# A change to a kernel

A Trainium2 kernel in Tile. Each change is traced through the code before it is run; then its result is given, and at the end why.

## The inputs

From the reference program:

~~~python
D_MODEL = 1024
BATCH = 1
SEQ = 256
DEPTH = 1
DEC_BATCH = 8
DEC_SEQ = 4
PAST_LEN = 2048
PAGE_SIZE = 128
D_CONV = D_MODEL // 2
CONV_WIDTH = 31
D_SSM = D_MODEL // 2
SSM_GROUP = 16
SSM_GROUPS = D_SSM // SSM_GROUP
SSM_STATE = 64
N_EXPERTS = 32
TOP_K = 4
D_FF = D_MODEL
SWIGLU_LIMIT = 7.0
SWIGLU_ALPHA = 1.702
DT_MIN = 1e-3
DT_MAX = 1e-1
LN_EPS = 1e-5
DN_ALPHA = (2 * DEPTH) ** 0.25
DN_BETA = (8 * DEPTH) ** -0.25
IN_COLS = 2 * D_CONV + D_SSM + 2 * D_MODEL
kernel_name = "gated_conv_s5_moe_decoder_step"
_first_inputs = setup_inputs
_narrow_inputs = setup_inputs
~~~

The reference program's inputs, by name, type and shape:

~~~text
x_prompt: float32 [1, 256, 1024]
x_sample: float32 [8, 4, 1024]
state_conv: float32 [1, 8, 30, 512]
state_ssm_re: float32 [1, 8, 32, 64]
state_ssm_im: float32 [1, 8, 32, 64]
c_prompt: float32 [1, 1024]
c_sample: float32 [8, 1024]
w_ada: float32 [1, 1024, 6144]
b_ada: float32 [1, 6144]
w_in: float32 [1, 1024, 3584]
b_in: float32 [1, 3584]
w_dw: float32 [1, 31, 512]
b_dw: float32 [1, 512]
conv_ln_g: float32 [1, 512]
conv_ln_b: float32 [1, 512]
w_pw: float32 [1, 512, 1024]
b_pw: float32 [1, 1024]
lam_re: float32 [1, 32, 64]
lam_im: float32 [1, 32, 64]
log_dt: float32 [1, 32]
b_re: float32 [1, 32, 64, 16]
b_im: float32 [1, 32, 64, 16]
c_re: float32 [1, 32, 16, 64]
c_im: float32 [1, 32, 16, 64]
d_skip: float32 [1, 32, 16]
w_sv: float32 [1, 512, 1024]
b_sv: float32 [1, 1024]
w_sg: float32 [1, 512, 1024]
b_sg: float32 [1, 1024]
w_out: float32 [1, 1024, 1024]
b_out: float32 [1, 1024]
ln1_g: float32 [1, 1024]
ln1_b: float32 [1, 1024]
w_router: float32 [1, 1024, 32]
b_router: float32 [1, 32]
w1: float32 [1, 32, 1024, 2048]
b1: float32 [1, 32, 2048]
w2: float32 [1, 32, 1024, 1024]
b2: float32 [1, 32, 1024]
ln2_g: float32 [1, 1024]
ln2_b: float32 [1, 1024]
~~~

## The kernel

This version passes the check below. Parts that the changes do not touch are left out, as marked.

~~~python
import concourse.bass as bass
from concourse import mybir
F32 = mybir.dt.float32
I32 = mybir.dt.int32
U32 = mybir.dt.uint32
BF16 = mybir.dt.bfloat16
F32R = mybir.dt.float32r
AF = mybir.ActivationFunctionType
ALU = mybir.AluOpType
PSUM = bass.MemoryType.PSUM
P = 128
LEAD, KEEP = 2, 4
ON = {"B00": "V", "B01": "V", "B20": "V", "B21": "V", "B31": "V", "C10": "V", "C11": "V", "C20": "V", "C21": "V", "C30":
      "V", "C31": "V", "C40": "V", "C41": "V", "H2": "G", "L11": "V", "M0": "G", "M1": "G", "M2": "G", "R00": "V", "R01": "G",
      "R11": "G", "R21": "G", "R31": "G", "T00": "V", "T01": "A", "T02": "V", "T03": "A", "T10": "V", "T11": "A", "T20": "V",
      "T21": "A", "T30": "V", "T32": "V", "U01": "A", "U02": "V", "U03": "V", "U11": "A", "U12": "V", "U22": "V", "U23": "V",
      "U30": "G", "U32": "V", "W0": "V", "W2": "V", "W4": "V", "a0": "G", "a2": "G", "b01": "V", "b02": "V", "b03": "V", "b11":
      "V", "b20": "V", "b21": "V", "b22": "V", "b23": "V", "b30": "G", "b32": "G", "b33": "V", "g2": "G", "l2": "G", "l5": "G",
      "l6": "G", "m5": "V", "m7": "V", "n31": "G", "n33": "G", "n51": "G", "o0": "V", "o2": "V", "o3": "V", "o6": "V", "o7": "V",
      "p2": "G", "p6": "G", "pw4": "V", "q10": "G", "q11": "G", "q12": "G", "q15": "G", "q2": "G", "q5": "G", "q9": "G", "s1":
      "G", "sg2": "G", "sv0": "G", "x0": "V", "x1": "V", "x2": "V", "x3": "V", "y00": "A", "y10": "A", "y12": "A", "y21": "V",
      "y22": "A", "y31": "V", "z0": "V", "z1": "V", "z2": "V", "z3": "V", "z4": "V", "z6": "V"}
ORDER = """C3 w0 C2 C0 W0 C1 s0 s1 w1 W1 s2 w2 W2 s3 U0 g0 U1 U3 U2 w3 m t C4 a0 D3 W3 S0 r m D1 S1 S2 L0 D1 R0 L1 R1 m m g1 R2 a1 T m
# ... lines 24 to 27 left out
MED = {"hh0": 0, "mg0": 0, "hh1": 1, "mg1": 1, "cb": 2, "mgh0": 2, "cs": 3, "mgh1": 3, "bb": 4, "H0": 4, "ge": 4, "sq": 4,
       "vh": 4, "xsq0": 4, "H1": 5, "yh": 5, "xa0": 5, "zs": 6, "rs": 6, "xa1": 6, "U": 7, "sv2": 7,
       "xsq1": 7, "b1m": 2, "v": 8, "hm0": 8, "scr": 7, "r4": 9, "yx": 9, "hm1": 9}
SBUF = 212 * 1024 - 4352
MAGIC = 12582912.0
TWO_PI = 6.283185
ALPHA = 2.0 ** 0.25
EPS = 1e-5
ENG = mybir.EngineType
NE = 32
NB = 9
TAIL = 0
NONE = 512
class Mem:
    def __init__(self, nc, size):
        nc.alloc_sbuf_tensor("sbuf", (P, size // 4), F32, side="right")
        self.nc, self.base, self.size, self.n = nc, nc.sbuf_top, size, 0
    def at(self, off, shape, dt, name):
        self.n += 1
        return self.nc.alloc_sbuf_tensor_at(f"{name}.{self.n}", list(shape), dt, offset=self.base + off)[:]
class Region:
    def __init__(self, mem, lo, hi):
        self.mem, self.lo, self.hi, self.tags = mem, lo, hi, {}
    def take(self, size):
        o = self.lo
        self.lo += -(-size // 32) * 32
        assert self.lo <= self.hi, (self.lo, self.hi)
        return o
    def reserve(self, tag, size, bufs=1):
        if tag not in self.tags:
            self.tags[tag] = [self.take(size) for _ in range(bufs)]
        return self.tags[tag]
    def tile(self, shape, dt, name, tag=None, bufs=1):
        size = 2 if dt == BF16 else 4
        for n in shape[1:]:
            size *= n
        o = self.reserve(tag or name, size, bufs)
        o.append(o.pop(0))
        return self.mem.at(o[-1], shape, dt, name)
class Slots:
    def __init__(self, mem, offs, words):
        self.mem, self.ready, self.words, self.held = mem, list(offs), words, {}
    def get(self, name, at=0):
        assert self.ready and name not in self.held, (name, list(self.held))
        self.held[name] = self.ready.pop(self.ready.index(at) if at else 0)
        return self.view(name, name)
    def view(self, name, new, lo=0, n=None):
        return self.mem.at(self.held[name] + 4 * lo, (P, n or self.words), F32, new)
    def free(self, *names):
        self.ready += [self.held.pop(n) for n in names]
def front(tc, A, O, cst, wr, mo, ms, fp, pm, hp, hl, h2, h2d, cm, posm, cnt, modd, rsc, b1h):
# ... lines 79 to 82 left out
    def psum(name, bufs=4, tag="mm"):
        return pm.tile([P, 512], F32, tag=tag, bufs=bufs, name=name)
    def tr(name):
        return psum(name, 3, "tr")
    def small(shape, name, dt=F32, r=fp):
        return r.tile(shape, dt, name)
    o = fp.take(2240)
    early, late = (Region(fp.mem, o, o + 2240) for _ in range(2))
    def med(name, shape=(4, 288), low=None):
        n = 1
        for d in shape:
            n *= d
        t = (ms.view(name, low) if low else ms.get(name, mo[MED[name]]))[:, 0:n]
        if len(shape) == 2:
            return t.rearrange("p (a b) -> p a b", a=shape[0])
        return t.rearrange("p (a b c) -> p a b c", a=shape[0], b=shape[1])
    def part(name, new, i, n):
        return ms.view(name, f"{new}{i}", 288 * n * i, 288 * n).rearrange("p (a b) -> p a b", a=n)
    def h512(name):
        return fp.tile([P, 512], F32, tag="sg", bufs=2, name=name)
    def split(x, hi, lo, e=nc.vector):
        nc.scalar.copy(hi.bitcast(F32R), x)
        e.tensor_tensor(lo.bitcast(F32R), x, hi, op=ALU.subtract)
    def on(key, least="V"):
        return {"V": V, "G": g, "A": nc.scalar}[ON.get(key, least)]
    def cp(key, out, in_, least="A"):
        e = on(key, least)
        (e.copy if e is nc.scalar else e.tensor_copy)(out, in_)
    def wsplit(name, x, half, k, e):
        hi = fp.tile([P, 1024], F32, tag="hi", bufs=3, name=f"{name}h{half}")
        lo = wr.view(name, f"{name}l{half}", 1024 * half, 1024)
        split(x[:, 1024 * half:1024 * half + 1024], hi, lo, e)
        return [y.rearrange("p (k n) -> p k n", k=k) for y in (hi, lo)]
    def mm3(out, w, x, ks=None, late=False):
        n = len(w)
        for k in ks or range(n):
            (wh, wl), (xh, xl) = ([a.bitcast(F32R) for a in p] for p in (w[k], x[k]))
            nc.tensor.matmul(out, wh, xh, start=k == 0, stop=False)
            nc.tensor.matmul(out, wh, xl, start=False, stop=False)
            if not late:
                nc.tensor.matmul(out, wl, xh, start=False, stop=k == n - 1)
        for k in range(n) if late else ():
            nc.tensor.matmul(out, w[k][1].bitcast(F32R), x[k][0].bitcast(F32R), start=False, stop=k == n - 1)
    def tp(out, in_):
        n = in_.shape[0]
        nc.tensor.transpose(out, in_, ident[0:n, 0:n])
    q = nc.scalar
    g = nc.gpsimd
    V = nc.vector
# ... lines 132 to 135 left out
    def load_ada0(k):
        wada.append(slot(f"wada0_{k}"))
        nc.sync.dma_start(wada[k], A["w_ada"][0, k * P:(k + 1) * P, 0:2048])
# ... lines 139 to 159 left out
    def vcol(n, j):
        return vt[:, off[n] + j:off[n] + j + 1]
    def vcols(n, k=8):
        return vt[:, off[n]:off[n] + k]
# ... lines 164 to 170 left out
    def mod_k(ps, k, w):
        for c in range(4):
            nc.tensor.matmul(ps[32 * c:32 * c + 32, :], cT[:, k, :], w[:, c * 512:c * 512 + 512],
                             start=k == 0, stop=k == 7, tile_position=(0, 32 * c))
    def mod_end(gi, m):
        pt = tr(f"tm{gi}")
        for i in range(4):
            tp(pt[:, i * P:i * P + P], m[:, i * P:i * P + P])
        o = small([P, 16, 9], f"md{gi}")
        tt(o.rearrange("p (c i) s -> p c i s", c=4), pt.rearrange("p (i c s) -> p c i s", i=4, c=4)[:, :, :, 0:9],
           vt[:, 16 * gi:16 * gi + 16].rearrange("p (c i) -> p c i", c=4).unsqueeze(3).to_broadcast([P, 4, 4, 9]), op=ALU.add)
        return o
# ... lines 183 to 199 left out
    def frac(x, tmp):
        V.tensor_scalar(tmp, x, MAGIC, None, op0=ALU.add)
        V.tensor_scalar(tmp, tmp, MAGIC, None, op0=ALU.subtract)
        tt(x, x, tmp, op=ALU.subtract)
# ... lines 204 to 237 left out
    def bc16(x):
        return x.unsqueeze(2).to_broadcast([P, 16, 16])
# ... lines 240 to 245 left out
    Q = [slot("Qre").rearrange("p (a s c) -> p a s c", a=16, s=4),
# ... lines 247 to 257 left out
    G = ((slice(0, 64), slice(0, 16)), (slice(64, 128), slice(16, 32)))
# ... lines 259 to 280 left out
    H = [med(f"H{i}", (16, 73)) for i in range(2)]
# ... lines 282 to 284 left out
    W = [slot(f"W{i}").rearrange("p (a q) -> p a q", a=16) for i in range(2)]
    def w_tr(n, ps):
        i, j = n // 4, n % 4
        for a in range(4):
            tp(ps[:, a * P:a * P + P], Q[i][:, 4 * j + a].rearrange("p s c -> p (s c)"))
        return n, ps
    def w_out(n, ps):
        i, j = n // 4, n % 4
        cp(f"W{n}", W[i][:, 4 * j:4 * j + 4], ps.rearrange("p (a q) -> p a q", a=4))
# ... lines 294 to 315 left out
    def weights():
        for nm in ORDER:
# ... lines 318 to 323 left out
            elif s == "q":
                yield nm, "w_in", 6 + j // 2, j % 2, 8
            elif s == "o" and j % 2 == 0:
                for n in ("sg", "sv"):
                    yield f"{n}{j}", f"w_{n}", j // 4, j // 2 % 2, 4
            elif s == "p" and j in (0, 2, 4, 6):
                yield f"pw{j}", "w_pw", j // 4, j // 2 % 2, 4
        for j in range(8):
            yield f"o{j}", "w_out", j // 2, j % 2, 8
    loads, nw, seen, md_n = [], 0, set(), 0
    for nm in ORDER:
        if nm == "m" and md_n % 9 < 8:
            loads.append((nw, 1, "w_ada", 8 + md_n // 9 * 8 + md_n % 9))
        md_n += nm == "m"
# ... lines 338 to 340 left out
    for i, (nm, n, b, *_) in enumerate(halves):
        if (n, b) not in seen:
            seen.add((n, b))
            loads.append((i - LEAD, 0, n, b))
# ... lines 345 to 347 left out
    def pump(n=None, b=None):
        while loads and (len(wr.ready) > KEEP or n and (n, b) not in loaded):
            m, i = loads.pop(0)
            t = loaded[m, i] = slot(f"{m}{i}")
            nc.sync.dma_start(t, A[m][i] if m != "w_ada" else A[m][0, i % 8 * P:(i % 8 + 1) * P, i // 8 * 2048:(i // 8 + 1) * 2048])
        return loaded.get((n, b))
    ws, todo, half = {}, iter(halves), {}
    def ahead(n=1):
        for _ in range(n):
            x = next(todo, None)
            if x:
                nm, n_, b, h, k = x
                ws[nm] = wsplit(f"{n_}{b}", pump(n_, b), h, k, on(nm, "G" if nm[0] in "po" else "V")) + [f"{n_}{b}"]
    def used(j):
        n = ws.pop(j)[2]
        half[n] = half.get(n, 0) + 1
        if half[n] == 2:
            wr.free(n)
# ... lines 366 to 369 left out
    for k in range(10):
        if k < 8:
# ... lines 372 to 375 left out
            else:
                e.tensor_scalar(x, x, md0[:, 8 + k, 0:1], md0[:, k, 0:1], op0=ALU.mult, op1=ALU.add)
        if k % 2 and k > 2:
            n = (k - 3) // 2
            split(hp[n], hh[n // 2][:, n % 2 * 2:n % 2 * 2 + 2], hl[n], on(f"M{n}"))
# ... lines 381 to 396 left out
    def proj(nm, x=hx, ps=None, ks=None):
        ps = ps or psum(f"z{nm}")
        h, l, _ = ws[nm]
        mm3(ps[:, 0:288], [(h[:, k], l[:, k]) for k in range(8)], x, ks, nm == "s0")
        if not ks or 7 in ks:
            used(nm)
        return ps[:, 0:288]
    ahead(3)
    cb = med("cb", (4, 286))
    cs = med("cs", (4, 8, 34))
# ... lines 407 to 412 left out
    U = med("U", (16, 72))
    X = {}
    def st_s(j):
        ps = proj(f"s{j}")
        nc.scalar.activation(zs[:, j], ps, AF.Identity, bias=vcol("b_in", 8 + j))
        ahead()
    def st_w(n):
        X[f"w{n}"] = [w_tr(i, tr(f"tW{i}")) for i in (2 * n, 2 * n + 1)]
    def st_W(n):
        for x in X[f"w{n}"]:
            w_out(*x)
        if n == 3:
            wr.free("Qre", "Qim")
    def st_C(k):
        make_cl(k)
        if k == 4:
            wr.free("pb")
            ms.free("s4a", "s4b")
    def st_U(r):
        for s in range(4):
            o = U.rearrange("p (j r) n -> p r j n", r=4)[32 * s:32 * s + 32, r]
            i_ = zs.rearrange("p j (n s) -> p s j n", s=4)[32 * r:32 * r + 32, s]
            cp(f"U{r}{s}", o, i_, "G" if s % 2 else "A")
    def st_g(j):
        pg = proj(f"g{j}")
        X["sg"] = h512(f"sgl{j}")[:, 0:288]
        nc.scalar.activation(X["sg"], pg, AF.Sigmoid, bias=vcol("b_in", 4 + j))
        ahead()
    def st_a(j):
        pa, sg = proj(f"a{j}"), X["sg"]
        V.scalar_tensor_tensor(cb[:, j, 30:286], pa[:, 0:256], vcol("b_in", j), sg[:, 0:256], op0=ALU.add, op1=ALU.mult)
        V.scalar_tensor_tensor(cs[:, j, :, 30:34], pa[:, 256:288].rearrange("p (s i) -> p s i", i=4), vcol("b_in", j),
                               sg[:, 256:288].rearrange("p (s i) -> p s i", i=4), op0=ALU.add, op1=ALU.mult)
        ahead()
    def st_e(_):
        g.dma_start(O["conv_s"], cs[:, :, :, 4:34])
        g.dma_start(O["conv_p"], cb[:, :, 256:286])
    v = []
    def vt_(j):
        if not v:
            v.append(med("v"))
        return v[0][:, j, 0:256] if isinstance(j, int) else v[0][:, j, 0:256]
    def conv2(j):
        V.tensor_scalar(vt_(j), cb[:, j, 0:256], wd[:, 0, j:j + 1], vcol("b_dw", j), op0=ALU.mult, op1=ALU.add)
        yield
        for k in range(1, 31):
            V.scalar_tensor_tensor(vt_(j), cb[:, j, k:k + 256], wd[:, k, j:j + 1], vt_(j), op0=ALU.mult, op1=ALU.add)
            yield
    def conv1(j, n):
        for k in range(31):
            t = fp.tile([P, n, 256], F32, tag="tap", bufs=2, name=f"tap{k}") if k else vt_(slice(j, j + n))
            for i in range(n):
                nc.scalar.activation(t[:, i], cb[:, j + i, k:k + 256], AF.Identity, scale=wd[:, k, j + i:j + i + 1],
                                     bias=0.0 if k else vcol("b_dw", j + i))
            if k:
                g.tensor_tensor(vt_(slice(j, j + n)), vt_(slice(j, j + n)), t, op=ALU.add)
            yield
    taps = {"D": (x for j in range(2) for x in conv2(j)), "A": conv1(2, 2)}
    def st_D(n):
        for _ in range(n):
            next(taps["D"], None)
    def st_A(n):
        for _ in range(n):
            next(taps["A"], None)
    vs = small([P, 4, 8, 4], "vs")
    def st_x(i):
        w = X[f"x{i}"] = slot(f"win{i}")
        t = w[:, 0:992].rearrange("p (s i k) -> p s i k", s=8, i=4)
        c = cs[:, i]
        c = bass.AP(tensor=c.tensor, offset=c.offset, ap=[c.ap[0], [34, 8], [1, 4], [1, 31]])
        w = wd[:, :, i].unsqueeze(1).unsqueeze(1).to_broadcast([P, 8, 4, 31])
        on(f"x{i}", "G").tensor_tensor(t, c, w, op=ALU.mult)
    def st_X(i):
        t = X[f"x{i}"][:, 0:992].rearrange("p (s i k) -> p s i k", s=8, i=4)
        V.tensor_reduce(vs[:, i], t, axis=mybir.AxisListType.X, op=ALU.add)
        wr.free(f"win{i}")
    gts = {}
    def gt(j):
        j = (j + 8) % 16
        if j // 6 not in gts:
            gts[j // 6] = slot(f"gt{j // 6}")
        return gts[j // 6][:, (j % 6) * 288:(j % 6) * 288 + 288]
    def st_q(j):
        ps = proj(f"q{j}")
        nc.scalar.activation(gt(j), ps, AF.Sigmoid, bias=vcol("b_in", 12 + j))
        ahead()
        X["gates"] = X.get("gates", 0) + 1
        if X["gates"] == 16:
            ms.free("hh0", "hh1")
    def st_m(_):
        next(steps)
    ssm = small([P, 2, 16, 8], "ssm")
    def st_S(n):
# ... lines 506 to 511 left out
        S = []
        for i in range(2):
            ps = psum(f"S{a0}_{i}")
            for a in range(na):
                nc.tensor.matmul(ps[:, a * 72:a * 72 + 72], W[i][:, a0 + a], U[:, a0 + a], start=True, stop=True)
            S.append(ps[:, 0:na * 72].rearrange("p (a n) -> p a n", a=na))
        sl = slice(a0, a0 + na)
# ... lines 519 to 526 left out
    def scan(i):
        wro = X["wro"]
        V.tensor_tensor_scan(wro[:, i * 1024:i * 1024 + 1024], X["r4"], wro[:, i * 1024:i * 1024 + 1024], 0.0, op0=ALU.mult, op1=ALU.add)
    after = (slice(1, 64), slice(0, 63)), (slice(72, 73), slice(63, 64))
    def st_r(_):
        X["r4"] = med("r4", (16, 64)).rearrange("p a n -> p (a n)")
        r4v = X["r4"].rearrange("p (a n) -> p a n", a=16)
        nc.scalar.copy(r4v, mag[:, 3].unsqueeze(2).to_broadcast([P, 16, 64]))
        g.memset(r4v[:, :, 0:1], 0.0)
# ... lines 536 to 572 left out
    def st_L(i):
        clt.append(slot(f"CL{i}").rearrange("p (a k c) -> p a k c", k=4, a=16))
        g.memset(clt[i], 0.0)
        for n, (rr, cc) in enumerate(G):
            cp(f"L{i}{n}", clt[i][rr, :, :, cc], cld[i][rr])
        if i:
            wr.free("CLd")
    def st_t(_):
        X["T"] = slot("T").rearrange("p (a q) -> p a q", a=16)
        g.memset(X["T"], 0.0)
        X["dg"] = h512("dg")[0:32].rearrange("p (a c) -> p a c", a=16)
        tt(X["dg"], ident[0:32, 0:32].unsqueeze(1).to_broadcast([32, 16, 32]), dsk.unsqueeze(2).to_broadcast([32, 16, 32]), op=ALU.mult)
    def st_T(_):
        ps, T, dg = psum("T"), X["T"], X["dg"]
        pv = ps.rearrange("p (j q) -> p j q", j=4)
        for j in range(4):
            for n in range(5):
                for r in range(4):
# ... lines 591 to 594 left out
                    elif n == 2:
                        nc.tensor.matmul(o[:, 0:32], ident[0:32, 0:32], dg[:, a], start=False, stop=True, **pos)
                    else:
                        nc.tensor.matmul(o[:, 32:P], bq[:, n - 3, a], clt[n - 3][:, a, 0:3].rearrange("p k c -> p (k c)"),
# ... lines 599 to 603 left out
    def st_y(r):
# ... lines 605 to 607 left out
        for j in range(4):
            a = 4 * j + r
            nc.tensor.matmul(ps[:, j], X["T"][:, a], U[:, a], start=True, stop=False)
            for i in range(2):
                nc.tensor.matmul(ps[:, j], clt[i][:, a].rearrange("p k c -> p (k c)"), H[i][:, a, 0:72], start=False, stop=i == 1)
# ... lines 613 to 637 left out
    def proj4(nm, j, x):
        h, l, _ = ws[f"{nm}{j - j % 2}"]
        c = slice(j % 2 * P, j % 2 * P + P)
        ps = psum(f"{nm}{j}")
        mm3(ps[:, 0:288], [(h[:, k, c], l[:, k, c]) for k in range(4)], x)
        if j % 2:
            used(f"{nm}{j - 1}")
            ahead()
        return ps[:, 0:288]
    def mg(j):
        return X["mg"][j][:, 0]
# ... lines 649 to 652 left out
    def st_M(_):
        g1c, a2, b2 = md[1][:, 0:8], md[2][:, 0:8], md[1][:, 8:16]
        X.update(g1c=g1c, a2=a2, b2=b2)
        g.tensor_tensor(gb, g1c, vcols("b_out").unsqueeze(2).to_broadcast(b9), op=ALU.mult)
        g.tensor_scalar(a2, a2, 1.0, None, op0=ALU.add)
        g.tensor_tensor(t9, a2, vcols("ln1_b").unsqueeze(2).to_broadcast(b9), op=ALU.mult)
        g.tensor_tensor(b2, b2, t9, op=ALU.add)
        g.tensor_tensor(a2, a2, vcols("ln1_g").unsqueeze(2).to_broadcast(b9), op=ALU.mult)
        g.tensor_scalar(lga[:, 0:8], vcols("ln1_g"), ALPHA, None, op0=ALU.mult)
        g.tensor_scalar(lga[:, 8:16], vcols("ln1_b"), ALPHA, None, op0=ALU.mult)
    def b84(x, h):
        return x[:, 4 * h:4 * h + 4, 1:9].unsqueeze(3).to_broadcast([P, 4, 8, 4])
    def smp(x):
        return x[:, :, 256:288].rearrange("p j (s i) -> p j s i", i=4)
# ... lines 667 to 681 left out
    def st_E(_):
        st_D(100)
        st_A(100)
        fp.tags["hi"].insert(0, min(fp.tags["tap"]))
        ms.free("cb", "cs")
        X["on512"] = small([P, P], "on512", r=late2)
        g.memset(X["on512"], 1.0 / 512.0)
        g.tensor_tensor(v[0][:, :, 256:288].rearrange("p j (s i) -> p j s i", i=4), vs,
                        vcols("b_dw", 4).unsqueeze(2).unsqueeze(3).to_broadcast([P, 4, 8, 4]), op=ALU.add)
# ... lines 691 to 704 left out
    M = (P, P, 32)
    lgt = small([P, 3, 32], "lgt", r=late)
    lgb = small([P, 3, 32], "lgb", r=late)
    def st_i(_):
        wrt = X["wrt"] = small([P, 8, 32], "wrt", r=late2)
        q.dma_start(wrt, A["w_router"][0].rearrange("(k p) e -> p k e", p=P))
        X["brt"] = small([P, 32], "brt", r=late)
        q.dma_start(X["brt"], A["b_router"].to_broadcast([P, 32]))
        X["tri"] = small([P, P], "tri", r=late2)
        q.dma_start(X["tri"], A["params"][:, 480:608])
    def st_I(_):
# ... lines 716 to 723 left out
        X["h2b"] = fp.tile([P, 2, 1024], F32, "h2b", "tab")
# ... lines 725 to 727 left out
    def st_h(i):
        m = M[i + 1]
        for h in range(2):
            ps = psum(f"h2b{i}_{h}")
            for k in range(4):
                nc.tensor.matmul(ps[0:m, k * P:k * P + P], X["bb"][i][:, 4 * h + k], ident, start=True, stop=True)
            nc.scalar.copy(X["h2b"][0:m, i, 512 * h:512 * h + 512], ps[0:m])
        ps = psum(f"lgb{i}")
        for k in range(8):
            nc.tensor.matmul(ps[0:m, 0:32], X["bb"][i][:, k], X["wrt"][:, k], start=k == 0, stop=k == 7)
        for t in (2,) if i else (0, 1):
            tt(lgb[0:m, t], ps[0:m, 0:32], X["brt"][0:m], op=ALU.add)
# ... lines 740 to 777 left out
    def st_k(_):
        ps = tr("g2")
        tp(ps[0:72, 0:P], md[2][:, 8:16].rearrange("p c s -> p (c s)"))
        g2 = h512("g2")[0:72, 0:P]
        nc.scalar.copy(g2, ps[0:72, 0:P])
        nc.sync.dma_start(modd.rearrange("s (c p) -> c s p", c=8), g2)
# ... lines 784 to 814 left out
    def mean_mm(j):
        nc.tensor.matmul(pmu[:, 0:288], on1k, xa[j // 4][:, j % 4], start=j == 0, stop=j == 7)
# ... lines 817 to 820 left out
    for j in range(8):
        ps = first[j][:, 0:288] if j < 3 else proj(f"o{j}", mp)
        ahead()
        xj = xa[j // 4][:, j % 4]
        V.scalar_tensor_tensor(xj[:, 0:256], ps[:, 0:256], g1c[:, j, 0:1], xj[:, 0:256], op0=ALU.mult, op1=ALU.add)
        ts = late.tile([P, 8, 4], F32, tag="ts", bufs=2, name=f"ts{j}")
# ... lines 827 to 839 left out
    def quads(ps, w, x, h, cols):
        for i in range(4):
            nc.tensor.matmul(ps[32 * i:32 * i + 32, cols], w[i], x[h][:, i, cols], start=h == 0, stop=h == 1, tile_position=(0, 32 * i))
# ... lines 843 to 858 left out
    for i, r in enumerate((cst["pm32"][:, 0:1], cst["pm32"])):
        for t in range(3):
            nc.tensor.matmul(ps[0:M[t], 96 + t:97 + t] if i == 0 else ps[0:M[t], 32 * t:32 * t + 32], ev[i][:, t * P:t * P + M[t]], r,
                             start=True, stop=True)
    nc.scalar.activation(rsc[:, 0:2], ps[:, 96:98], AF.Sqrt, bias=cst["eps"])
    nc.scalar.activation(rsc[0:32, 2:3], ps[0:32, 98:99], AF.Sqrt, bias=cst["eps"][0:32])
# ... lines 865 to 873 left out
    def to_rows(t, h):
        ps, m = psum(f"th{t}_{h}"), M[t]
        for i in range(4):
            tp(ps[0:m, i * P:i * P + P], hm[h][:, i, t * P:t * P + m])
        c = slice(512 * h, 512 * h + 512)
        V.scalar_tensor_tensor(h2[0:m, t, c], ps[0:m], rsc[0:m, t:t + 1], h2b[0:m, t // 2, c], op0=ALU.mult, op1=ALU.add)
# ... lines 880 to 896 left out
    to_rows(0, 1)
    nc.tensor.matmul(ps, tri, msk, start=True, stop=False)
    nc.tensor.matmul(ps[:, 1:3], ones[:, 0:1].to_broadcast([P, P]), msk[:, 0:1].to_broadcast([P, 2, 32]), start=False, stop=False)
    nc.tensor.matmul(ps[:, 2], ones[:, 0:1].to_broadcast([P, P]), msk[:, 1], start=False, stop=True)
    V.tensor_copy(cnt[32:33], ps[32:33, 2])
    V.scalar_tensor_tensor(posm, ps, 1.0, msk, op0=ALU.add, op1=ALU.mult)
# ... lines 903 to 920 left out
def moe(tc, sb, wring, pm, ident, iotaj, h2, h2d, h2off, cm, posm, cnt, b1s3, sel, place, acc, accs, w1, w2, tail, pre, ln_rows, first, final):
# ... lines 922 to 924 left out
    def at_(o, shape, name):
        return sb.mem.at(o, shape, F32, name)
    def bank(tag, name):
        return pm.tile([P, 512], F32, tag=tag, bufs=1, name=name)
    o_ac, o_g1, o_sg, o_ht, o_yp, o_y1, o_g, o_gst, o_ac2, o_atx, o_tab = (
        place[n] for n in ("acts", "g1", "sg", "ht", "ysp", "y1", "G", "gst", "acts2", "atx", "tab"))
    acts = [at_(o + 1024 * j, [P, 256], f"acts{2 * i + j}") for i, o in enumerate((o_ac, o_ac2, o_ac2 + 2048)) for j in range(2)]
    ats = [at_(o + 1024 * j, [P, 256], f"at{2 * i + j}") for i, o in enumerate((o_sg, o_atx)) for j in range(2)]
    gs, gsx = (at_(h2off + 4096 * i, [P, 1024], f"gs{i}") for i in range(2))
    ht, htx = at_(o_ht, [P, 8, P], "ht"), at_(h2off + 8192, [P, 8, P], "htx")
    tabs = [(t[:, 0:2], t[:, 2:3].bitcast(U32)) for t in (at_(o_tab + 32 * i, [P, 3], f"tab{i}") for i in range(5))]
    ysp = at_(o_yp, [P, 1024], "ysp")
    ysx = at_(o_y1, [P, 1024], "ysx")
    wt = {}
    b1v = b1s3.rearrange("p (u c n) -> p u c n", u=2, c=4)
    todo = [(e, i) for e in range(NE) for i in range(12)]
    at = (NE - 1) * 12 + TAIL
    todo[at:at] = [(NE, i) for i in range(len(tail))]
    def load(n):
        for e, i in todo[:n]:
            t = wring.get(f"w_{e}_{i}").rearrange("p (h d) -> p h d", h=2)
            if e == NE:
                tail[i](t)
            elif i < 8:
                nc.sync.dma_start(t.rearrange("p h d -> p (h d)"), w1[e, i * P:(i + 1) * P, :])
            else:
                nc.sync.dma_start(t, w2[e, (i - 8) * 2 * P:(i - 7) * 2 * P, :].rearrange("(h p) d -> p h d", p=P))
            wt.setdefault(e, []).append(t)
        del todo[:n]
    def done(e, ks):
        wring.free(*(f"w_{e}_{k}" for k in ks))
        load(len(ks))
    def onehot(e, lo=None, o=o_g):
        s = at_(o, [P, 3, P], f"S_{e}_{lo}")
        if lo is None:
            o, bc = s.rearrange("p t (n s) -> p t n s", n=2), [P, 3, 2, 64]
            i, x = iotaj[:, 0:64].unsqueeze(1).unsqueeze(2), posm[:, :, e:e + 2].unsqueeze(3)
        else:
            o, bc = s, [P, 3, P]
            i, x = iotaj[:, lo:lo + P].unsqueeze(1), posm[:, :, e:e + 1]
        nc.vector.tensor_tensor(o, i.to_broadcast(bc), x.to_broadcast(bc), op=ALU.is_equal)
        return s
    def lists(e, s, tab, pair):
        nm, n = f"_{e}_{pair}", 4 if pair else 2
        (tf, ti), ps = tab, pm.tile([P, 512], F32, tag="m", bufs=2, name=f"li_{e}_{pair}")
        for t in range(3):
            nc.tensor.matmul(ps[:, 0:n], s[:, t], cm[:, t].rearrange("p e c -> p (e c)")[:, 2 * e:2 * e + n], start=t == 0, stop=t == 2)
        nc.vector.tensor_scalar(tf[:, 0:1], ps[:, 1:2], float(NONE), None, op0=ALU.add)
        nc.vector.tensor_copy(ti, tf[:, 0:1])
        for i in range(2) if pair else ():
            nc.vector.tensor_copy(tf[64 * i:64 * i + 64, 1:2], ps[64 * i:64 * i + 64, 2 * i:2 * i + 1])
        if not pair:
            nc.vector.tensor_copy(tf[:, 1:2], ps[:, 0:1])
    def fetch(g, tab):
        nc.gpsimd.indirect_dma_start(out=g, out_offset=None, in_=h2d, in_offset=bass.IndirectOffsetOnAxis(ap=tab[1], axis=0),
                                     bounds_check=287, oob_is_err=False)
    def columns(nm, gs=gs):
        for h in range(2):
            tp = pm.tile([P, 4, P], F32, tag="m", bufs=2, name=f"gt{nm}_{h}")
            for i in range(4):
                nc.tensor.transpose(tp[:, i], gs[:, P * (4 * h + i):P * (4 * h + i) + P], ident)
            (nc.vector.tensor_copy if h else nc.scalar.copy)(ht[:, 4 * h:4 * h + 4], tp)
    def columns_x(nm, m):
        r = slice(64 * m, 64 * m + 64)
        tp = pm.tile([P, 8, 64], F32, tag="m", bufs=2, name=f"gt{nm}")
        for k in range(8):
            nc.tensor.transpose(tp[:, k], gsx[r, P * k:P * k + P], ident[r, r])
        nc.scalar.copy(htx[:, :, r], tp)
    def silu(nm, a, g, m=0):
        g1 = at_(o_g1 + 1024 * m, [P, 256], f"g1{nm}")
        nc.vector.tensor_scalar_min(g1, g[:, 0:256], 7.0)
        sg = at_(o_sg + 1024 * m, [P, 256], f"sg{nm}")
        nc.scalar.activation(sg, g1, AF.Sigmoid, scale=1.702)
        nc.vector.tensor_scalar(a, g[:, 256:512], -7.0, 7.0, op0=ALU.max, op1=ALU.min)
        nc.vector.scalar_tensor_tensor(a, a, 1.0, g1, op0=ALU.add, op1=ALU.mult)
        nc.vector.tensor_tensor(a, a, sg, op=ALU.mult)
    def ff1_mm(e, h, w, outs, fill={}):
        for c, (o, tp) in enumerate(outs):
            nc.tensor.matmul(o, sel[0:96, e:e + 1].to_broadcast([96, w]), b1v[0:96, :, c, :], start=True, stop=False, tile_position=tp)
        for k in range(8):
            if k in fill:
                fill[k]()
            wk = wt[e][k].rearrange("p u (c n) -> p c u n", c=4)
            for c, (o, tp) in enumerate(outs):
                nc.tensor.matmul(o, h[:, k], wk[:, c], start=False, stop=k == 7, tile_position=tp)
    def ff1(e, b, fill={}):
        gu = bank("ABC"[b and 1 + b % 2], f"gu_{e}_{b}")
        outs = [(gu[32 * c:32 * c + 32, :].rearrange("p (u n) -> p u n", u=2), (0, 32 * c)) for c in range(4)]
        h = htx[:, :, 32 * b - 64:32 * b - 32] if b > 1 else ht[:, :, 64 * (e % 2) + 32 * b:64 * (e % 2) + 32 * b + 32]
        ff1_mm(e, h, 32, outs, fill)
        silu(f"_{e}_{b}", acts[b], gu, b % 2)
    def act_tr(nm, bs, tag="D"):
        tp = bank(tag, f"at{nm}")
        for m, (a, t) in enumerate(bs):
            for h in range(2):
                o = 256 * m + 128 * h
                nc.tensor.transpose(tp[:, o:o + P], a[:, h * P:h * P + P], ident)
        for m, (a, t) in enumerate(bs):
            nc.scalar.copy(t, tp[:, 256 * m:256 * m + 256])
    def ff2(e, b, ys, r, fill={}):
        y = bank("CBA"[b and 1 + b % 2], f"y_{e}_{b}")
        at = ats[b if b < 2 else 2 + b % 2]
        for kt in range(8):
            if kt in fill:
                fill[kt]()
            c, h = kt // 2, kt % 2
            for q in range(4):
                nc.tensor.matmul(y[32 * q:32 * q + 32, 0:256], at[:, h * P + 32 * c:h * P + 32 * c + 32],
                                 wt[e][8 + c][:, h, 256 * q:256 * q + 256], start=kt == 0, stop=kt == 7, tile_position=(0, 32 * q))
        for q in range(4):
            i, s = slice(32 * q, 32 * q + 32), slice(256 * q, 256 * q + 256)
            if e + 1 == NE and b < 2:
                nc.vector.tensor_tensor(wt[NE][0][r:r + 32, 0, s], y[i, 0:256], wt[NE][1][i, 0, s], op=ALU.mult)
            (nc.vector.tensor_copy if q % 2 and b else nc.scalar.copy)(ys[r:r + 32, s], y[i, 0:256])
    def gates(o, nm, tab):
        g = at_(o, [P, 288], f"gst{nm}")
        nc.vector.tensor_scalar(g, iotaj[:, 0:288], tab[0][:, 0:1], tab[0][:, 1:2], op0=ALU.is_equal, op1=ALU.mult)
        return g
    def scatter(nm, gst, ys, gated=False):
        for t in range(2):
            for n in range(2):
                sc = pm.tile([P, 512], F32, tag="sc", bufs=2, name=f"sc{nm}_{t}_{n}")
                nc.tensor.matmul(sc, gst[:, t * P:t * P + P], ys[:, n * 512:n * 512 + 512], start=True, stop=True)
                a = acc[:, t, n * 512:n * 512 + 512]
                if gated:
                    u = at_(o_g1, [P, 512], f"u{nm}_{t}_{n}")
                    nc.vector.tensor_tensor(u, sc, wt[NE][1][:, 0, n * 512:n * 512 + 512], op=ALU.mult)
                    sc = u
                nc.vector.tensor_tensor(a, a, sc, op=ALU.add)
        ss = pm.tile([P, 512], F32, tag="sc", bufs=2, name=f"ss{nm}")
        for c in range(4):
            nc.tensor.matmul(ss[32 * c:32 * c + 32, 0:256], gst[:, 256:288], ys[:, c * 256:c * 256 + 256],
                             start=True, stop=True, tile_position=(0, 32 * c))
        ss = ss[:, 0:256]
        if gated:
            u = at_(o_atx, [P, 256], f"us{nm}")
            nc.vector.tensor_tensor(u, ss, wt[NE][1][:, 1, 256:512], op=ALU.mult)
            ss = u
        nc.vector.tensor_tensor(accs, accs, ss, op=ALU.add)
    def more(e, reg):
        nm, tab = f"_{e}_m", tabs[4]
        lists(e, onehot(e, 192), tab, 0)
        fetch(gsx, tab)
        def part(m):
            columns_x(f"{nm}{m}", m)
            gu = [bank("BC"[i], f"gu{nm}{m}_{i}") for i in range(2)]
            ff1_mm(e, htx[:, :, 64 * m:64 * m + 64], 64,
                   [(gu[c // 2][64 * (c % 2):64 * (c % 2) + 64, :].rearrange("p (u n) -> p u n", u=2), (0, 64 * (c % 2))) for c in range(4)])
            for i in range(2):
                silu(f"{nm}{m}_{i}", ats[2 + i], gu[i], i)
            act_tr(f"{nm}{m}", list(zip(ats[2:], ats[:2])))
            y = bank("B", f"y{nm}{m}")
            for kt in range(8):
                c, h = kt // 2, kt % 2
                for q in range(2):
                    nc.tensor.matmul(y[64 * q:64 * q + 64, :], ats[c // 2][:, h * P + 64 * (c % 2):h * P + 64 * (c % 2) + 64],
                                     wt[e][8 + c][:, h, 512 * q:512 * q + 512], start=kt == 0, stop=kt == 7, tile_position=(0, 64 * q))
            for q in range(2):
                nc.scalar.copy(ysx[64 * m:64 * m + 64, 512 * q:512 * q + 512], y[64 * q:64 * q + 64, :])
        part(0)
        with tc.If(reg > 256):
            part(1)
        scatter(nm, gates(o_atx, nm, tab), ysx, e + 1 == NE)
    def hint(e, reg, half, b):
        tc.mark_branch_hint_location(f"{half}{e}_{b}", hint=reg > 32 * b, engines=engs)
    def tokens(e):
        reg = nc.values_load(cnt[32:33, e:e + 1], engines=with_pool, min_val=0, max_val=288)
        hint(e, reg, "a", 1)
        return reg
    def rest(e, reg, half, f, b=1):
        with tc.If(reg > 32 * b, label=f"{half}{e}_{b}"):
            if b < 5:
                hint(e, reg, half, b + 1)
            end = f(b)
            if b < 5:
                rest(e, reg, half, f, b + 1)
            if end:
                end()
    def ph1(e, reg):
        def f(b):
            if b in (2, 4):
                columns_x(f"_{e}_{b}", b // 2 - 1)
            ff1(e, b)
            if b == 5:
                with tc.If(reg > 192):
                    more(e, reg)
        rest(e, reg, "a", f)
        hint(e, reg, "b", 1)
        ff1(e, 0, {5: lambda: act_tr(f"_{e}_1", [(acts[1], ats[1])])})
    def ph2(e, reg):
        def f(b):
            end, fill = None, {}
            if b == 2:
                nm = f"_{e}_x"
                gst = gates(o_g, nm, tabs[2 + e % 2])
                def end():
                    scatter(nm, gst, ysx, e + 1 >= NE)
            if b < 5:
                fill[4] = lambda: act_tr(f"_{e}_{b + 1}", [(acts[b + 1], ats[2 + (b + 1) % 2])])
            ff2(e, b, *((ysp, 64 * (e % 2) + 32) if b == 1 else (ysx, 32 * b - 64)), fill)
            return end
        rest(e, reg, "b", f)
        return None if e + 1 == NE else tokens(e + 1)
    steps = pre()
    load(len(wring.ready))
    def step(n=1):
        for _ in range(n):
            if "xa" in wring.held and next(steps, 0) == 0:
                load(1)
    with tc.manual_schedule(engines={ENG.PE, ENG.DVE, ENG.Activation, ENG.Pool}):
        s, sx = onehot(0, o=o_sg), onehot(0, 64)
        reg = tokens(0)
        for h in range(2):
            g = pm.tile([P, 512], F32, tag="m", bufs=2, name=f"ga{h}")
            for t in range(3):
                nc.tensor.matmul(g, s[:, t], h2[:, t, 512 * h:512 * h + 512], start=t == 0, stop=t == 2)
            (nc.vector.tensor_copy if h else nc.scalar.copy)(acc[:, 0, 512 * h:512 * h + 512], g)
        columns("_0", acc[:, 0])
        lists(0, s, tabs[0], 1)
        lists(0, sx, tabs[2], 0)
        for t in (accs, ysp[0:64], ysx, *acts[1:], acc, gsx, gs):
            nc.gpsimd.memset(t, 0.0)
        fetch(gsx, tabs[2])
        for e in range(NE):
            last, j = e + 1 == NE, e // 2
            if not last:
                s = onehot(e + 1, 64)
            ph1(e, reg)
            done(e, range(8))
            if e % 2 == 0 and e:
                scatter(f"_{e}", gst, ysp)
            if not last:
                lists(e + 1, s, tabs[2 + (e + 1) % 2], 0)
                fetch(gsx, tabs[2 + (e + 1) % 2])
            reg = ph2(e, reg)
            if e:
                step()
            if e == 1 or e and e % 2 == 0:
                gst = gates(o_gst, f"_{e}", tabs[j % 2])
            if e % 2 == 0 and e + 2 < NE:
                lists(e + 2, onehot(e + 2), tabs[(j + 1) % 2], 1)
                fetch(gs, tabs[(j + 1) % 2])
            if e == NE - 2:
                x, g = wt[NE]
                for t in range(2):
                    nc.gpsimd.tensor_tensor(acc[:, t], acc[:, t], g[:, 0], op=ALU.mult)
                    nc.gpsimd.tensor_tensor(acc[:, t], acc[:, t], x[:, t], op=ALU.add)
                nc.gpsimd.tensor_tensor(accs, accs, g[:, 1, 256:512], op=ALU.mult)
                nc.gpsimd.tensor_tensor(accs, accs, g[:, 1, 0:256], op=ALU.add)
            if last:
                nc.gpsimd.tensor_tensor(wt[NE][0][0:64, 0], ysp[0:64], wt[NE][1][0:64, 0], op=ALU.mult)
                ln_rows()
            act_tr(f"_{e}", [(acts[0], ats[0])])
            if last:
                nc.scalar.activation(at_(o_g, [P, 1], "sqrt"), ident[:, 0:1], AF.Sqrt)
                p1 = first("")
            elif e % 2:
                columns(f"_{e + 1}")
            ff2(e, 0, ysp, 64 * (e % 2))
            done(e, range(8, 12))
            if last:
                final("", p1, gst, wt[NE][0][:, 0], ysp, wt[NE][1])
            if e == 0:
                step(3)
                nc.gpsimd.memset(ysp[64:128], 0.0)
def kernel_body(tc, A, O, ring):
    nc = tc.nc
    mem = Mem(nc, SBUF)
    cp = Region(mem, 0, 33 * 1024 + 512)
    with tc.tile_pool(name="dram", bufs=1, space=bass.MemoryType.DRAM) as dr:
        cc = cp.tile([P, 480], F32, name="consts")
        nc.scalar.dma_start(cc, A["params"][:, 0:480])
        ones = cp.tile([P, 4], F32, name="ones")
        nc.vector.memset(ones, 1.0)
        eps = cp.tile([P, 1], F32, name="eps")
        nc.vector.memset(eps, EPS)
        cst = {"ident": cc[:, 0:128], "iota": cc[:, 128:448], "pm32": cc[:, 448:480], "ones": ones, "eps": eps, "lga": cp.tile([P, 16], F32, name="lga")}
        o = cp.take(12288)
        hp, hl = ([mem.at(o + 2304 * i, [P, 2, 288], F32, f"{n}{i}") for i in range(4)] for n in ("hp", "hl"))
        h2off = o
        h2 = mem.at(h2off, [P, 3, 1024], F32, "h2")
        cm = cp.tile([P, 3, 32, 2], F32, name="cm")
        comb = cm[:, :, :, 0]
        posm = cp.tile([P, 3, 32], F32, name="posm")
        cnt = cp.tile([P, 32], I32, name="cnt")
        sel = cp.tile([P, 32], BF16, name="sel")
        nc.vector.tensor_copy(sel, cc[:, 448:480])
        rsc = cp.tile([P, 3], F32, name="rsc")
        b1h = cp.tile([P, 2048], BF16, name="b1h")
        h2d = dr.tile([288, 1024], F32, name="h2d")
        modd = dr.tile([9, 1024], F32, name="modd")
        x1d = dr.tile([256, 1024], F32, name="x1d")
        xsd = dr.tile([P, 256], F32, name="xsd")
        wr = Slots(mem, [cp.take(0) + 8192 * i for i in range(ring)], 2048)
        o = cp.lo + 8192 * ring
        fp, sb = Region(mem, o, SBUF), Region(mem, o, SBUF)
        mo = [fp.take(4672) for _ in range(4)]
        fp.reserve("hi", 4096, 3)
        fp.reserve("tap", 2048, 2)
        m6 = [fp.take(4672) for _ in range(6)]
        mo += [m6[i] for i in (0, 4, 5, 1, 2, 3)]
        fp.reserve("tab", 8192)
        ms = Slots(mem, mo, 1168)
        with tc.tile_pool(name="fps", bufs=1, space=PSUM) as pm:
            with tc.manual_schedule(engines={ENG.PE, ENG.DVE, ENG.Activation, ENG.Pool}):
                xa, lga = front(tc, A, O, cst, wr, mo, ms, fp, pm, hp, hl, h2, h2d, cm, posm, cnt, modd, rsc, b1h)
        with tc.tile_pool(name="mps", bufs=1, space=PSUM) as pm:
            place = {}
            def put(end, **sizes):
                for n, size in sizes.items():
                    place[n] = sb.take(size)
                assert sb.lo <= end, (sb.lo, end)
                sb.lo = end
            wr.ready += [sb.take(8192) for _ in range((m6[4] - sb.lo) // 8192)]
            put(m6[4], acts=2048, accs=1024, G=1536)
            wr.ready.append(sb.take(8192))
            wr.get("xa", m6[4])
            put(m6[5] + 4672, gst=1152)
            put(SBUF, acts2=4096, atx=2048, acc=8192, ysp=4096, y1=4096, g1=2048, ht=4096, sg=2048, tab=160)
            acc = mem.at(place["acc"], [P, 2, 1024], F32, "acc")
            accs = mem.at(place["accs"], [P, 256], F32, "accs")
            b2s = mem.at(place["ysp"], [96, 1024], F32, "b2")[64:96]
            nc.gpsimd.dma_start(b2s, A["b2"][0])
            ident = cst["ident"]
            def pre():
                ps = pm.tile([P, 512], F32, tag="m", bufs=2, name="cbt")
                for t in range(3):
                    nc.tensor.transpose(ps[0:32, t * P:t * P + P], comb[:, t, :], ident)
                cbt = mem.at(place["sg"], [96, 288], F32, "cbts")[64:96]
                nc.scalar.copy(cbt, ps[0:32, 0:288])
                for t in range(2):
                    for n in range(2):
                        ps = pm.tile([P, 512], F32, tag="sc", bufs=2, name=f"b2_{t}_{n}")
                        nc.tensor.matmul(ps, cbt[:, t * P:t * P + P], b2s[:, n * 512:n * 512 + 512], start=True, stop=True)
                        a = acc[:, t, n * 512:n * 512 + 512]
                        nc.vector.tensor_tensor(a, a, ps, op=ALU.add)
                ps = pm.tile([P, 512], F32, tag="sc", bufs=2, name="b2_s")
                for c in range(4):
                    nc.tensor.matmul(ps[32 * c:32 * c + 32, 0:256], cbt[:, 256:288], b2s[:, c * 256:c * 256 + 256],
                                     start=True, stop=True, tile_position=(64, 32 * c))
                nc.vector.tensor_tensor(accs, accs, ps[:, 0:256], op=ALU.add)
                yield
                ps = pm.tile([P, 512], F32, tag="sc", bufs=2, name="rsb")
                dg = mem.at(place["G"], [P, 3, P], F32, "dg")
                for t in range(3):
                    m = P if t < 2 else 32
                    nc.vector.tensor_scalar(dg[0:m, t, 0:m], ident[0:m, 0:m], rsc[0:m, t:t + 1], None, op0=ALU.mult)
                    nc.tensor.matmul(ps[:, t * P:t * P + m], ones[0:m, 0:1].to_broadcast([m, P]), dg[0:m, t, 0:m], start=True, stop=True)
                for j in range(8):
                    x = xa[j // 4][:, j % 4]
                    nc.vector.tensor_tensor(x, x, ps[:, 0:288], op=ALU.mult)
                    nc.gpsimd.tensor_scalar(x, x, lga[:, j:j + 1], lga[:, 8 + j:9 + j], op0=ALU.mult, op1=ALU.add)
                yield
                ys = mem.at(place["acts2"], [P, 1024], F32, "x1s")
                for t in range(2):
                    for h in range(2):
                        ps = pm.tile([P, 512], F32, tag="m", bufs=2, name=f"tx{t}_{h}")
                        for i in range(4):
                            nc.tensor.transpose(ps[:, i * P:i * P + P], xa[h][:, i, t * P:t * P + P], ident)
                        nc.scalar.copy(ys[:, 512 * h:512 * h + 512], ps)
                    nc.scalar.dma_start(x1d[t * P:t * P + P], ys)
                    if t:
                        break
                    ps = pm.tile([P, 512], F32, tag="m", bufs=2, name="txs")
                    xs = mem.at(place["G"], [P, 256], F32, "x1ss")
                    for j in range(8):
                        c, i = j // 2, j % 2
                        nc.tensor.matmul(ps[32 * c:32 * c + 32, i * P:i * P + P], xa[j // 4][:, j % 4, 256:288], ident,
                                         start=True, stop=True, tile_position=(0, 32 * c))
                    nc.scalar.copy(xs, ps[:, 0:256])
                    nc.scalar.dma_start(xsd, xs)
                    yield
                wr.free("xa")
            def tail_x(t):
                nc.sync.dma_start(t, x1d.rearrange("(t p) d -> p t d", t=2))
            def tail_g(t):
                nc.sync.dma_start(t[:, 0], modd[0:1, 0:1024].to_broadcast([P, 1024]))
                nc.sync.dma_start(t[:, 1, 0:256], xsd)
                for c in range(4):
                    n = slice(256 * c, 256 * c + 256)
                    nc.sync.dma_start(t[32 * c:32 * c + 32, 1, 256:512], modd[1:9, n].unsqueeze(1).to_broadcast([8, 4, 256]))
                    for i, w in enumerate(("ln2_g", "ln2_b")):
                        nc.sync.dma_start(t[32 * c:32 * c + 32, 1, 512 + 256 * i:768 + 256 * i], A[w][:, n].to_broadcast([32, 256]))
            lnt = mem.at(h2off, [P, 2, 1024], F32, "lnt")
            yp = O["y_prompt"].rearrange("b (t p) d -> p (b t) d", p=P)
            H = [slice(0, 512), slice(512, 1024)]
            def ln_rows():
                for i, n in enumerate(("ln2_g", "ln2_b")):
                    nc.sync.dma_start(lnt[:, i], A[n].to_broadcast([P, 1024]))
            def psum(name, tag):
                return pm.tile([P, 512], F32, tag=tag, bufs=1 + (len(tag) > 1), name=name)
            def first(nm):
                p1 = [psum(f"s1{h}{nm}", "AB"[h]) for h in range(2)]
                for h in range(2):
                    nc.tensor.matmul(p1[h], ident, acc[:, 1, H[h]], start=True, stop=False)
                return p1
            def final(nm, p1, gst, ysg, ys, g):
                V = nc.vector
                m4 = mem.at(place["G"], [P, 4, 32], F32, "m4")
                sts = [mem.at(place["y1"] + 64 * t, [P, 2, 6], F32, f"fst{t}") for t in range(2)]
                mvs = [mem.at(place["y1"] + 128 + 32 * t, [P, 4], F32, f"fmv{t}") for t in range(3)]
                sq = mem.at(place["y1"] + 256, [P, 16], F32, "fsq")
                u = mem.at(place["g1"], [P, 256], F32, "ul")
                def share(t, h, ps, first=True):
                    nc.tensor.matmul(ps, gst[:, t * P:t * P + P], ysg[:, H[h]], start=first, stop=True)
                def rstd(mv, var):
                    nc.scalar.activation(mv[:, 2:3], var, AF.Sqrt, bias=eps)
                    return lambda: V.reciprocal(mv[:, 2:3], mv[:, 2:3])
                def norm(out, s, mv, gg, bb):
                    V.scalar_tensor_tensor(out, s, mv[:, 0:1], gg, op0=ALU.subtract, op1=ALU.mult)
                    V.scalar_tensor_tensor(out, out, mv[:, 2:3], bb, op0=ALU.mult, op1=ALU.add)
                def norm_p(out, s, mv, gg, bb, first=True):
                    if first:
                        V.tensor_scalar(mv[:, 3:4], mv[:, 0:1], mv[:, 2:3], -1.0, op0=ALU.mult, op1=ALU.mult)
                    nc.scalar.activation(out, s, AF.Identity, bias=mv[:, 3:4], scale=mv[:, 2:3])
                    nc.gpsimd.tensor_tensor(out, out, gg, op=ALU.mult)
                    nc.gpsimd.tensor_tensor(out, out, bb, op=ALU.add)
                p0 = [psum(f"s0{h}{nm}", "sc") for h in range(2)]
                for h in range(2):
                    share(0, h, p0[h])
                ss = psum(f"ss{nm}", "D")
                for c in range(4):
                    nc.tensor.matmul(ss[32 * c:32 * c + 32, 0:256], gst[:, 256:288], ys[:, c * 256:c * 256 + 256],
                                     start=True, stop=True, tile_position=(0, 32 * c))
                for h in range(2):
                    share(1, h, p1[h], False)
                V.tensor_scalar(m4, cst["pm32"].unsqueeze(1).to_broadcast([P, 4, 32]), 0.25, None, op0=ALU.mult)
                m4 = m4.rearrange("p c n -> p (c n)")
                for h in range(2):
                    V.tensor_tensor(acc[:, 0, H[h]], acc[:, 0, H[h]], p0[h], op=ALU.add)
                    V.bn_stats(sts[0][:, h], acc[:, 0, H[h]])
                V.bn_aggr(mvs[0][:, 0:2], sts[0])
                r0 = rstd(mvs[0], mvs[0][:, 1:2])
                V.tensor_tensor(u, ss[:, 0:256], g[:, 1, 256:512], op=ALU.mult)
                r0()
                for h in range(2):
                    norm_p(acc[:, 0, H[h]], acc[:, 0, H[h]], mvs[0], lnt[:, 0, H[h]], lnt[:, 1, H[h]], h == 0)
                V.tensor_tensor(accs, accs, u, op=ALU.add)
                V.bn_stats(sq[:, 0:6], accs)
                V.bn_aggr(sq[:, 8:10], sq[:, 0:6])
                mm = psum(f"fm{nm}", "sc")
                nc.tensor.matmul(mm[:, 0:1], m4, sq[:, 8:9], start=True, stop=True)
                V.bn_stats(sts[1][:, 0], p1[0])
                mv = mvs[2]
# ... lines 1369 to 1374 left out
                mm = psum(f"fv{nm}", "sc")
                nc.tensor.matmul(mm[:, 0:1], m4, sq[:, 11:12], start=True, stop=True)
                r1()
                r2 = rstd(mv, mm[:, 0:1])
# ... lines 1379 to 1387 left out
_RAW = ['x_prompt', 'x_sample', 'w_ada', 'w_router', 'b_router',
        'w1', 'b1', 'w2', 'b2', 'ln2_g', 'ln2_b']
_OUT = [('y_prompt', (1, 256, 1024)), ('y_sample', (128, 256)), ('states', (128, 2, 16, 9)),
        ('conv_s', (128, 4, 8, 30)), ('conv_p', (128, 4, 30))]
_RING = 12
def _layout(I):
    import numpy as np
    f = np.float32
    def cols(v):
        return v.reshape(-1, 128).T
    def gp(v):
        return v.reshape(16, 128).T
# ... lines 1400 to 1403 left out
    parts = [np.eye(128), np.broadcast_to(np.arange(320), (128, 320)), np.tile(np.eye(32), (4, 1)),
             np.triu(np.ones((128, 128)), 1),
             c.T.reshape(8, 128, 9).transpose(1, 0, 2).reshape(128, 72),
             gp(I['lam_re'][0]), gp(I['lam_im'][0]), gp(np.repeat(I['log_dt'][0], 64)), np.tile(I['d_skip'][0].reshape(16, 32).T, (4, 1))]
# ... lines 1408 to 1415 left out
    L = {n: I[n] for n in _RAW}
# ... lines 1417 to 1424 left out
def _unlayout(R):
    import numpy as np
    st = R['states'].reshape(2, 64, 2, 16, 9).transpose(2, 4, 3, 0, 1).reshape(2, 9, 32, 64)
    cs = R['conv_s'].transpose(2, 3, 1, 0).reshape(1, 8, 30, 512)
    cp = R['conv_p'].transpose(2, 1, 0).reshape(1, 1, 30, 512)
    c = np.ascontiguousarray
    return (R['y_prompt'], c(R['y_sample'].reshape(4, 8, 4, 256).transpose(1, 2, 0, 3)).reshape(8, 4, 1024), c(cp), c(st[0:1, 0:1]), c(st[1:2, 0:1]), c(cs), c(st[0:1, 1:]), c(st[1:2, 1:]))
def kernel(**inputs):
# ... lines 1433 to 1438 left out
    for name, a in _layout({n: np.asarray(v) for n, v in inputs.items()}).items():
        arrays[f"in_{name}_dram"] = a
        A[name] = nc.dram_tensor(f"in_{name}_dram", a.shape, mybir.dt.from_np(a.dtype), kind="ExternalInput").ap()
    for name, shape in _OUT:
        O[name] = nc.dram_tensor(f"out_{name}_dram", shape, F32, kind="ExternalOutput").ap()
# ... lines 1444 to 1448 left out
~~~

## The check

Each version is built for the chip and then run in the instruction-level simulator with its race detector on. The run must end, and the outputs must be finite and agree with the reference within bounds. A version can fail by a data race, a semaphore race, a deadlock, NaN or inf, wrong values, a read of memory that it has not written, or a refusal by the build. The simulator fills memory that was never written with NaN and refuses most reads of bytes that still belong to an earlier tile. Tile gives a tile its slot at its first write; tiles of one tag take their slots in the order in which the code first writes them, while other ready work may be reordered; a deadlock over slots is found when the kernel is built.

## Change 1, to the kernel above

~~~diff
--- before.py
+++ after.py
@@ -1145,25 +1145,30 @@
         for t in (accs, ysp[0:64], ysx, *acts[1:], acc, gsx, gs):
             nc.gpsimd.memset(t, 0.0)
         fetch(gsx, tabs[2])
+        ahead, sp = True, onehot(2, o=o_g1)
         for e in range(NE):
             last, j = e + 1 == NE, e // 2
             if not last:
                 s = onehot(e + 1, 64)
+            if ahead:
+                lists(e + 2, sp, tabs[(j + 1) % 2], 1)
+                fetch(gs, tabs[(j + 1) % 2])
+            if not last:
+                lists(e + 1, s, tabs[2 + (e + 1) % 2], 0)
             ph1(e, reg)
             done(e, range(8))
             if e % 2 == 0 and e:
                 scatter(f"_{e}", gst, ysp)
             if not last:
-                lists(e + 1, s, tabs[2 + (e + 1) % 2], 0)
                 fetch(gsx, tabs[2 + (e + 1) % 2])
             reg = ph2(e, reg)
             if e:
                 step()
             if e == 1 or e and e % 2 == 0:
                 gst = gates(o_gst, f"_{e}", tabs[j % 2])
-            if e % 2 == 0 and e + 2 < NE:
-                lists(e + 2, onehot(e + 2), tabs[(j + 1) % 2], 1)
-                fetch(gs, tabs[(j + 1) % 2])
+            ahead = e % 2 and e + 3 < NE
+            if ahead:
+                sp = onehot(e + 3, o=o_g1)
             if e == NE - 2:
                 x, g = wt[NE]
                 for t in range(2):
~~~

### Trace

1. Hunks, in order.
- a) Before the loop: `sp = onehot(2, o=o_g1)`, a new [P,3,128] F32 tensor at `place["g1"]`; `ahead = True`.
- b) Top of the trip, under `ahead`: pair `lists(e + 2, sp, tabs[(j + 1) % 2], 1)` and `fetch(gs, ...)`, moved up from after `ph2`. PSUM tag "m", `tabs[0..1]`, `gs`.
- c) `lists(e + 1, s, tabs[2 + (e + 1) % 2], 0)` moves ahead of `ph1`; its `fetch(gsx, ...)` stays. Reads `s` at `o_g`.
- d) After `gates`: `ahead = e % 2 and e + 3 < NE`, `sp = onehot(e + 3, o=o_g1)`.

2. Indices. e=0: a) gives pair 2,3, `lists(2, sp, tabs[1], 1)`. End of e=0: `0 % 2` is false. End of e=1: `onehot(4)`, used at e=2 by `lists(4, sp, tabs[0], 1)`. End of e=27: `onehot(30)`, used at e=28. End of e=29: `32 < 32` is false. The set e=0,2,...,28 equals the old `e % 2 == 0 and e + 2 < NE`. `posm[:, :, 30:32]` is in range.

3. Size. `sp` is 3×128×4 = 1536 bytes, `g1=2048`; it fits. DVE writes SBUF from SBUF operands, and PE reads it as the stationary operand, both legal.

4. Is `sp` overwritten between its write and `lists`? The other writers of `o_g1` are `silu`'s `g1`, gated `scatter`'s `u` and `final`'s `ul`. After the end-of-trip `onehot` on odd e come `act_tr` (bank D, `ats[0]` at `o_sg`), `columns` (`ht`), `ff2(e, 0, ...)` (`ysp`), `done`, then `onehot(e + 1, 64)` at `o_g`. None touches `o_g1`. The next `silu` is inside `ph1`, traced after `lists`. Gated use needs `e + 1 >= NE`, when no `sp` is live. The reuse of these bytes under new tensor names (`g1_{e}_{b}`, then `S_4_None`) is of the same kind as each new `g1{nm}`: written whole by its own instruction before any read.

5. Is `gs` refilled too early? `columns(f"_{e + 1}")` on odd e reads `gs` at the end of that trip; the fetch at the top of the next even trip is traced after it, on the same tensor. At e=0, `columns("_0", acc[:, 0])` does not read `gs`, and `memset(gs)` precedes the fetch. `gs` aliases `h2[:, 0]`, whose last read (`ga{h}`) precedes that memset. The next reader is `columns` at the end of e+1, so the data arrive in time.

6. Pair tables. Readers: `fetch(gs, ...)` and `gates(o_gst, f"_{e}", tabs[j % 2])` at e=1 and at even e≥2.
- Before the loop: `lists(0, s, tabs[0], 1)`, pair 0,1.
- e=0 top: `tabs[1]` gets pair 2,3.
- e=1: j=0, `gates` reads `tabs[0]`, pair 0,1.
- e=2 top: `tabs[0]` gets pair 4,5, after that read; then `scatter` uses the stored `gst`; `gates` reads `tabs[1]`, pair 2,3.
- e=4 top: `tabs[1]` gets pair 6,7; it was last read at e=2; `gates` reads `tabs[0]`, pair 4,5.
- e=30: j=15, `gates` reads `tabs[1]`, written at e=28 (j=14, (15)%2=1) with pair 30,31.
Every read finds its own pair.

7. Extra tables, hunk c. `tabs[2 + (e + 1) % 2]` was last read by `gates(o_g, nm, tabs[2 + e % 2])` in `ph2(e - 1)` and by the `fetch(gsx)` of trip e-2. `ph2(e)` reads the other parity. At e=0, `tabs[3]` is written while `fetch(gsx, tabs[2])` reads `tabs[2]`, 32 bytes apart. The fetch still follows `ph1`, whose `columns_x` reads the present `gsx`. `more` uses `tabs[4]` only. `s` at `o_g` is now consumed before `more`'s `onehot(e, 192)` reuses `o_g`, a shorter live range than before.

8. PSUM tag "m", bufs=2. Even trips take two `li_` tiles in a row; each is read at once by DVE in `lists`, so `columns_x` in `ph1` gets a released slot. At e=0 the earlier "m" tiles are all drained. Each group opens with `start=t == 0` in its own bank. No tile spans an `If`.

9. Waits and neighbours. No hand-written semaphore is moved; Tile generates them from tensor accesses. The aliased edge `silu` write over `sp` against the PE read in `lists`: DVE runs `tensor_scalar(tf[:, 0:1], ps[:, 1:2], ...)`, which waits for the group's last matmul, before `silu`'s `tensor_scalar_min(g1, ...)` in its FIFO queue. In the other direction, ACT's read of `g1` in `silu` precedes the DVE `tensor_tensor(a, a, sg)` that waits on it, and the `onehot` is later on DVE. At a), earlier users of those bytes lie in `front`, partly left out. On Pool, `fetch(gs)` now follows `fetch(gsx, tabs[2])` at e=0; the two DMAs write disjoint 4096-byte ranges and only read `h2d`.

10. Weighing. No fault was followed to a failure. The riskiest new access is `sp` in `o_g1`, shared with `silu`; it is closed by `lists(e + 2, sp, ...)` standing before `ph1(e, reg)` and by the DVE chain of step 9. A race on aliased bytes at a) remains a smaller possibility. The version is expected to pass.

Verdict before the run: it passes the check (chance of passing: 80 in 100).

### Result

The version passed the check. It also gave the right result on a Trainium2 chip.

## Why change 1 passed

A near version read memory that it had not written, or went out of bounds:

~~~text
RuntimeError: Attempt to read data for sbuf tensor ysx.369_2965 (id: 375) accessed memory that's potentially conflicting with
  - S_8_None.613_8681 (line 47, 
~~~

From that version to this one:

~~~diff
--- before.py
+++ after.py
@@ -1146,5 +1146,5 @@
             nc.gpsimd.memset(t, 0.0)
         fetch(gsx, tabs[2])
-        ahead, sp = True, onehot(2, o=o_y1)
+        ahead, sp = True, onehot(2, o=o_g1)
         for e in range(NE):
             last, j = e + 1 == NE, e // 2
@@ -1169,5 +1169,5 @@
             ahead = e % 2 and e + 3 < NE
             if ahead:
-                sp = onehot(e + 3, o=o_y1)
+                sp = onehot(e + 3, o=o_g1)
             if e == NE - 2:
                 x, g = wt[NE]
~~~

The most fragile point is where the new one-hot `sp` (3×128×4 = 1536 bytes per partition) lives. The message and the check give the rule: most reads are refused while the bytes were last written under another tensor's name.

`o=o_g1` satisfies it. Each later user (`g1{nm}`, `u`, `ul`) is a fresh tensor, written whole before it is read. `lists(e + 2, sp, ...)` also reads `sp` before `ph1` reaches `silu`.

The near version used `o_y1`, the home of `ysx`, which is made once and cleared once by the `memset` before the loop. `ff2` rewrites only `ys[r:r + 32, s]` for the blocks that run: rows 0:32 for b=2. `scatter(nm, gst, ysx, ...)` reads all 128 rows. In the passing kernel that single `memset` covers the unwritten rows, and no other tensor is written on those bytes until `final`, after the last `scatter` of `ysx`.

With `o_y1`, columns 0:384 of those rows belonged to the one-hot. `S_8_None` is written at the end of e=5 by `onehot(e + 3, ...)`, so the refused read is likely the `scatter` of expert 6 or 7. On a chip, those rows would likely hold 0 or 1 against zero gates and add nothing (not run).

The trace in hindsight. The forecast was right, and for the right cause. Step 4 decided it: no writer of `o_g1` stands between `onehot` and `lists`, and each tensor there is written whole before it is read. That is the property `ysx` lacks in the near version.

Step 8 has one false statement. "Even trips take two `li_` tiles in a row" holds for e=0 to 28, but e=30 takes one, because `ahead` is false after e=29.

Step 9 rested on left-out lines of `front` for the first `onehot(2, o=o_g1)`. The race detector reported nothing there, which settles that doubt for the check.

To carry over. When a new temporary is placed on bytes that another tensor uses, check whether that tensor is rewritten whole before each read. The hazard is a tensor like `ysx`, which relies on one early `memset` for rows that only conditional blocks write.
